# A change to a kernel

A Trainium2 kernel in raw Bass. Each change is traced through the code before it is run; then its result is given, and at the end why.

## The inputs

From the reference program:

~~~python
D_MODEL = 1024
BATCH = 1
SEQ = 512
DEPTH = 1
DEC_BATCH = 8
DEC_SEQ = 8
PAST_LEN = 4096
PAGE_SIZE = 128
D_INNER = 2 * D_MODEL
SSD_HEAD_DIM = 64
SSD_HEADS = D_INNER // SSD_HEAD_DIM
SSD_GROUPS = 4
HEADS_PER_GROUP = SSD_HEADS // SSD_GROUPS
D_STATE = 128
D_CONV = 4
CONV_DIM = D_INNER + 2 * SSD_GROUPS * D_STATE
SSD_CHUNK = 128
MLA_HEADS = 8
Q_LORA = D_MODEL // 4
KV_LORA = D_MODEL // 4
QK_NOPE = 128
ROPE_DIM = 64
V_HEAD = 128
ROPE_THETA = 10000.0
ATTN_SCALE = (QK_NOPE + ROPE_DIM) ** -0.5
Q_BLOCK = 128
N_EXPERTS = 32
TOP_K = 4
D_FF = D_MODEL
SWIGLU_ALPHA = 1.702
SWIGLU_LIMIT = 7.0
MOE_BLOCK = 128
DN_ALPHA = (2 * DEPTH) ** 0.25
DN_BETA = (8 * DEPTH) ** -0.25
LN_EPS = 1e-5
RMS_EPS = 1e-6
IN_SIZES = (Q_LORA, KV_LORA, ROPE_DIM, D_INNER, CONV_DIM, SSD_HEADS, D_MODEL, D_MODEL)
IN_SPLITS = tuple(int(s) for s in np.cumsum(IN_SIZES)[:-1])
D_IN_TOTAL = int(sum(IN_SIZES))
kernel_name = 'hybrid_ssd_mla_moe_deepnorm_step'
~~~

The reference program's inputs, by name, type and shape:

~~~text
x_prompt: float32 [1, 512, 1024]
x_sample: float32 [8, 8, 1024]
cache_kv_latent: float32 [1, 320, 128, 256]
cache_k_rope: float32 [1, 320, 128, 64]
state_ssm: float32 [1, 8, 32, 64, 128]
state_conv: float32 [1, 8, 3, 3072]
page_table: int32 [8, 32]
w_in: float32 [1, 1024, 7776]
ssd_conv_w: float32 [1, 4, 3072]
ssd_conv_b: float32 [1, 3072]
ssd_dt_bias: float32 [1, 32]
ssd_a_log: float32 [1, 32]
ssd_d: float32 [1, 32]
ssd_norm_g: float32 [1, 2048]
mla_q_norm_g: float32 [1, 256]
w_q_b: float32 [1, 256, 1536]
mla_kv_norm_g: float32 [1, 256]
w_kv_b: float32 [1, 256, 2048]
w_branch_a: float32 [1, 2048, 1024]
w_branch_b: float32 [1, 1024, 1024]
w_out: float32 [1, 1024, 1024]
ln1_g: float32 [1, 1024]
ln1_b: float32 [1, 1024]
router_w: float32 [1, 1024, 32]
router_b: float32 [1, 32]
exp_w_gu: float32 [1, 32, 1024, 2048]
exp_b_gu: float32 [1, 32, 2048]
exp_w_down: float32 [1, 32, 1024, 1024]
exp_b_down: float32 [1, 32, 1024]
ln2_g: float32 [1, 1024]
ln2_b: float32 [1, 1024]
~~~

## The kernel

This version passes the check below. Parts that the changes do not touch are left out, as marked.

~~~python
import math
from contextlib import ExitStack, contextmanager
import numpy as np
import concourse.bass as bass
from concourse import mybir
F32 = mybir.dt.float32
F32R = mybir.dt.float32r
I32 = mybir.dt.int32
U32 = mybir.dt.uint32
ALU = mybir.AluOpType
ACT = mybir.ActivationFunctionType
AX = mybir.AxisListType.X
P = 128
D = 1024
SEQ = 512
NSEQ, TS = 8, 8
NS = NSEQ * TS
T = SEQ + NS
NT = 5
ROWS = [P, P, P, P, NS]
KD = D // P
# ... lines 22 to 24 left out
HEADS, NOPE, ROPE, VH = 8, 128, 64, 128
QL = KVL = 256
QH = NOPE + ROPE
DI = 2048
G, HG, PD, NST = 4, 8, 64, 128
SH = G * HG
GW = HG * PD
# ... lines 32 to 49 left out
C_Q, C_KV, C_KR, C_Z = 0, QL, QL + KVL, QL + KVL + ROPE
C_X = C_Z + DI
C_DT = C_X + CONV
C_GA = C_DT + SH
# ... lines 54 to 123 left out
def signals(nc, stage):
    made = []
    def make(name):
        made.append(nc.alloc_semaphore(f"{stage}_{name}"))
        return made[-1]
    yield make
    nc.clear_and_free_semaphores(made)
    nc.all_engine_barrier()
def token_dram(prompt, sample, i):
    return prompt[P * i:P * (i + 1), :] if i < NT - 1 else sample
def stage_latents(nc, io, sb):
# ... lines 135 to 137 left out
    with ExitStack() as ctx:
        sem = ctx.enter_context(signals(nc, "latents"))
        buf = lambda n, s: ctx.enter_context(nc.sbuf_tensor(n, s, F32))
# ... lines 141 to 151 left out
        banks = ctx.enter_context(nc.psum_tensor("banks", [P, 8, 512], F32))
        page_in, paged, next_in = sem("page_in"), sem("paged"), sem("next_in")
        const_in, dt_in, g_in = sem("const_in"), sem("dt_in"), sem("g_in")
        w_in_ = [sem(f"w_in{c}") for c in range(CHUNKS)]
# ... lines 156 to 162 left out
        with nc.Block() as block:
            @block.sync
            def _(sp):
# ... lines 166 to 169 left out
                for c in range(CHUNKS):
                    ks = slice(PER_CHUNK * c, PER_CHUNK * (c + 1))
                    sp.dma_start(w_all[:, ks, 0:C_Z], w_view[:, ks, 0:C_Z]).then_inc(w_in_[c], 16)
                    if c == 0:
                        sp.dma_start(w_all[:, :, C_Z:N_ALL], w_view[:, :, C_DT:C_GA]).then_inc(dt_in, 16)
# ... lines 175 to 324 left out
def stage_prompt_attention(nc, io, sb):
    with ExitStack() as ctx:
        sem = ctx.enter_context(signals(nc, "prompt_attention"))
        buf = lambda n, s: ctx.enter_context(nc.sbuf_tensor(n, s, F32))
# ... lines 329 to 343 left out
        banks = ctx.enter_context(nc.psum_tensor("banks2", [P, 8, 512], F32))
# ... lines 345 to 355 left out
        with nc.Block() as block:
# ... lines 357 to 456 left out
            def _(act):
# ... lines 458 to 474 left out
                for a in range(2):
                    act.activation(kr_hi[a * ROPE:(a + 1) * ROPE], sb.krT[:, 0:SEQ], ACT.Copy).then_inc(kr_high, 1)
# ... lines 477 to 502 left out
            def _(dve):
# ... lines 504 to 533 left out
                for a in range(2):
                    dve.tensor_tensor(kr_lo[a * ROPE:(a + 1) * ROPE], sb.krT[:, 0:SEQ], kr_hi[0:ROPE].bitcast(F32), ALU.subtract).then_inc(kr_low, 1)
# ... lines 536 to 563 left out
def stage_sample_attention(nc, io, sb):
# ... lines 565 to 572 left out
    with ExitStack() as ctx:
        sem = ctx.enter_context(signals(nc, "sample_attention"))
        buf = lambda n, s: ctx.enter_context(nc.sbuf_tensor(n, s, F32))
# ... lines 576 to 605 left out
        banks = ctx.enter_context(nc.psum_tensor("banks3", [P, 8, 512], F32))
# ... lines 607 to 610 left out
        p_ready, p_out = [sem("p_ready0"), sem("p_ready1")], [sem("p_out0"), sem("p_out1")]
# ... lines 612 to 614 left out
        summed, merged, shifted, weighed, o_turned, ol_out, val_in = (sem(n) for n in (
# ... lines 616 to 618 left out
        with nc.Block() as block:
# ... lines 620 to 647 left out
            def _(pe):
# ... lines 649 to 655 left out
                def turn(n):
                    b, half = step(n)
                    pe.wait_ge(expd, n + 1)
                    for g in range(2):
                        if n >= 1:
                            pe.wait_ge(p_out[g], n)
# ... lines 662 to 685 left out
                def values(n):
# ... lines 687 to 689 left out
                    for k in range(BLK):
                        if k % 4 == 0:
                            pe.wait_ge(p_out[k // 4], n + 1)
# ... lines 693 to 713 left out
            def _(act):
                def copies(n):
# ... lines 716 to 718 left out
                    for g in range(2):
                        act.wait_ge(p_ready[g], n + 1)
                        act.activation(probT[:, n % 2, 4 * g:4 * g + 4, :], banks[:, 4 + g, :].rearrange("p (k n) -> p k n", k=4),
                                       ACT.Copy).then_inc(p_out[g], 1)
# ... lines 723 to 741 left out
                act.wait_ge(merged, 3)
                act.activation(share[:], share[:], ACT.Exp).then_inc(merged, 1)
                act.wait_ge(merged, 8)
# ... lines 745 to 752 left out
            def _(dve):
# ... lines 754 to 819 left out
                ins.then_inc(merged, 1)
                dve.wait_ge(merged, 1)
                dve.tensor_tensor(top[:, :, 0:1], stat[:, :, 0:1], other[:, :, 0:1], ALU.min).then_inc(merged, 1)
                dve.wait_ge(merged, 2)
                dve.tensor_tensor(share[:, :, 0:1], top[:, :, 0:1], stat[:, :, 0:1], ALU.subtract)
                dve.tensor_tensor(share[:, :, 1:2], top[:, :, 0:1], other[:, :, 0:1], ALU.subtract).then_inc(merged, 1)
                dve.wait_ge(merged, 4)
                dve.tensor_tensor(share2[:, :, 0:1], share[:, :, 0:1], stat[:, :, 1:2], ALU.mult)
                dve.tensor_tensor(share2[:, :, 1:2], share[:, :, 1:2], other[:, :, 1:2], ALU.mult).then_inc(merged, 1)
                dve.wait_ge(merged, 5)
                dve.tensor_tensor(top[:, :, 1:2], share2[:, :, 0:1], share2[:, :, 1:2], ALU.add).then_inc(merged, 1)
                dve.wait_ge(merged, 6)
                dve.reciprocal(top[:, :, 1:2], top[:, :, 1:2]).then_inc(merged, 1)
                dve.wait_ge(merged, 7)
                dve.tensor_tensor(share2[:, :, 0:1], share[:, :, 0:1], top[:, :, 1:2], ALU.mult).then_inc(merged, 1)
                dve.wait_ge(merged, 8)
# ... lines 836 to 845 left out
def stage_merge(nc, io, sb, gate_col, w, x_of, nk, tag):
    with ExitStack() as ctx:
        sem = ctx.enter_context(signals(nc, "merge" + tag))
        buf = lambda n, s, d=F32: ctx.enter_context(nc.sbuf_tensor(n + tag, s, d))
        ns = nk
        w_raw = buf("w_raw", [P, KD + ns, P])
        w_hi, w_lo = buf("w_mhi", [P, 2, KD + ns, P], F32R), buf("w_mlo", [P, 2, KD + ns, P], F32R)
        x_hi, x_lo = buf("x_mhi", [P, KD, T], F32R), buf("x_mlo", [P, KD, T], F32R)
        y_hi, y_lo = buf("y_mhi", [P, nk, T], F32R), buf("y_mlo", [P, nk, T], F32R)
        sig = buf("sig", [P, 2, T])
        banks = ctx.enter_context(nc.psum_tensor("banks" + tag, [P, 8, 512], F32))
        w_in_, y_w_in, gate_low = sem("w_in"), sem("y_w_in"), sem("gate_low")
        gate_high = sem("gate_high")
        w_high, w_low, t_high, t_low = sem("w_high"), sem("w_low"), sem("t_high"), sem("t_low")
        o_ready, o_out = sem("o_ready"), sem("o_out")
        gate_ready, y_ready, sig_out, prod_out = sem("gate_ready"), sem("y_ready"), sem("sig_out"), sem("prod_out")
# ... lines 862 to 865 left out
        with nc.Block() as block:
            @block.sync
            def _(sp):
                for m in range(n_m):
                    if m >= 1:
                        sp.wait_ge(w_low, m)
                    sp.dma_start(w_raw[:, 0:KD, :], gate_view[:, :, gate_col + m * P:gate_col + (m + 1) * P]).then_inc(w_in_, 16)
                    sp.dma_start(w_raw[:, KD:KD + ns, :], w_view[:, :, m * P:(m + 1) * P]).then_inc(y_w_in, 16)
            @block.tensor
            def _(pe):
# ... lines 876 to 893 left out
                for m in range(n_m):
# ... lines 895 to 897 left out
                    else:
                        pe.wait_ge(w_low, m + 1)
                    if m >= 2:
                        pe.wait_ge(sig_out, m - 1)
                        pe.wait_ge(prod_out, m - 1)
                    products(m, 0, KD, x_hi, x_lo, b).then_inc(gate_ready, 1)
                    if m == 0:
                        pe.wait_ge(w_low, 1)
                    products(m, KD, nk, y_hi, y_lo, b + 2).then_inc(y_ready, 1)
            @block.scalar
            def _(act):
                def high(m):
# ... lines 910 to 913 left out
                    act.activation(w_hi[:, m % 2], w_raw[:], ACT.Copy).then_inc(w_high, 1)
# ... lines 915 to 917 left out
                act.activation(w_hi[:, 0, 0:KD], w_raw[:, 0:KD], ACT.Copy).then_inc(gate_high, 1)
                act.wait_ge(y_w_in, 16)
                act.activation(w_hi[:, 0, KD:KD + ns], w_raw[:, KD:KD + ns], ACT.Copy).then_inc(w_high, 1)
# ... lines 921 to 924 left out
                for m in range(n_m):
# ... lines 926 to 929 left out
                    if m >= 2:
                        act.wait_ge(prod_out, m - 1)
                    act.activation(sig[:, m % 2, :].rearrange("p (a n) -> p a n", a=2), banks[:, b:b + 2, 0:H2], ACT.Sigmoid).then_inc(sig_out, 1)
            @block.vector
            def _(dve):
                def low(m):
                    dve.wait_ge(w_high, m + 1)
                    dve.tensor_tensor(w_lo[:, m % 2], w_raw[:], w_hi[:, m % 2].bitcast(F32), ALU.subtract).then_inc(w_low, 1)
# ... lines 938 to 941 left out
                for j in range(KD):
                    tile_low(j)
                    dve.wait_ge(o_ready, j + 1)
                    dve.tensor_copy(sb.oT[:, j, SEQ:T], banks[:, 4 + j % 4, 0:NS]).then_inc(o_out, 1)
                dve.wait_ge(gate_high, 1)
                dve.tensor_tensor(w_lo[:, 0, 0:KD], w_raw[:, 0:KD], w_hi[:, 0, 0:KD].bitcast(F32), ALU.subtract).then_inc(gate_low, 1)
                dve.wait_ge(w_high, 1)
                dve.tensor_tensor(w_lo[:, 0, KD:KD + ns], w_raw[:, KD:KD + ns], w_hi[:, 0, KD:KD + ns].bitcast(F32), ALU.subtract).then_inc(w_low, 1)
# ... lines 950 to 952 left out
                for m in range(n_m):
                    b = 4 * (m % 2)
                    if 1 <= m < n_m - 1:
                        low(m + 1)
                    dve.wait_ge(y_ready, m + 1)
# ... lines 958 to 993 stand in the diff
                    p, m = divmod(u, NM)
                    pe.wait_ge(w_low, u + 1)
                    if 4 <= u < NM + 4:
                        pe.wait_ge(sig_out, u - 3)
                    elif u >= NM + 4:
                        pe.wait_ge(prod_out, u - NM - 3)
                    for k in range(KD):
# ... lines 1001 to 1003 left out
                        for wp, parts in ((w_hi, (hi_of(t), lo_of(t))), (w_lo, (hi_of(t),))):
                            for n, part in enumerate(parts):
                                for piece in range(2):
                                    mm = pe.matmul(bank_of(u)[:, piece], wp[:, u % NW, k, :], part[:, piece * H2:(piece + 1) * H2],
                                                   start=(k == 0 and wp is w_hi and n == 0), stop=(k == KD - 1 and wp is w_lo))
                    mm.then_inc(w_used, 1)
            @block.scalar
            def _(act):
                def high(u):
                    act.wait_ge(raw_in[u % NR], 16 * (u // NR + 1))
                    if u >= NW:
                        act.wait_ge(w_used, u - NW + 1)
                    act.activation(w_hi[:, u % NW], w_raw[:, u % NR], ACT.Copy).then_inc(w_high, 1)
                def tile_high(t):
                    if t == 2 * KD:
                        act.wait_ge(w_used, NM)
# ... lines 1020 to 1026 stand in the diff
                    if u % NM < 4 and u < 2 * NM:
                        for j in range(2):
                            tile_high(KD * (u // NM + 1) + 2 * (u % NM) + j)
                    if u + NW < NU:
                        high(u + NW)
                    if u < NM:
                        act.wait_ge(w_used, u + 1)
                        act.activation(in_two(sig[:, u, :]), bank_of(u), ACT.Sigmoid).then_inc(sig_out, 1)
            @block.vector
            def _(dve):
                def low(u):
                    dve.wait_ge(w_high, u + 1)
# ... lines 1039 to 1048 stand in the diff
                    if u % NM < 4 and u < 2 * NM:
                        for j in range(2):
                            tile_low(KD * (u // NM + 1) + 2 * (u % NM) + j)
                    if u + NW < NU:
                        low(u + NW)
                    if u >= NM:
                        v, m = u - NM, u % NM
                        dve.wait_ge(w_used, u + 1)
# ... lines 1057 to 1065 stand in the diff
    LP = SEQ + KC - 1
    LS = TS + KC - 1
    with ExitStack() as ctx:
        sem = ctx.enter_context(signals(nc, "conv"))
        buf = lambda n, s: ctx.enter_context(nc.sbuf_tensor(n, s, F32))
        CW = 256
        NC = CONV // CW
        w = buf("w_x", [P, KD, CW])
        w_hi, w_lo = (ctx.enter_context(nc.sbuf_tensor(n, [P, 2, KD, CW], F32R)) for n in ("wx_hi", "wx_lo"))
        x_hi, x_lo = (ctx.enter_context(nc.sbuf_tensor(n, [P, KD, T], F32R)) for n in ("xc_hi", "xc_lo"))
        small = buf("small", [NR, CONV])
        smallT = buf("smallT", [P, NCT, NR])
        pre = buf("pre", [P, 3, LP + NSEQ * LS])
        acc = buf("acc", [P, 2, T])
        lastT = buf("lastT", [P, NCT, NO])
        last = small[0:NO, :]
        banks = ctx.enter_context(nc.psum_tensor("banks5", [P, 8, 512], F32))
        small_in, w_in_, first_in = sem("small_in"), sem("w_x_in"), [sem("first_in0"), sem("first_in1")]
        first_high, first_low = sem("first_high"), sem("first_low")
        x_high, x_low, w_high, w_low = sem("x_high"), sem("x_low"), sem("w_high"), sem("w_low")
# ... lines 1086 to 1090 left out
        w_view = io.w_in.rearrange("(k p) n -> p k n", p=P)
        sample = lambda slot: pre[:, slot, LP:].rearrange("p (b t) -> p b t", b=NSEQ)
        with nc.Block() as block:
            @block.sync
            def _(sp):
# ... lines 1096 to 1099 left out
                sp.dma_start(small[B0:NR, :], io.conv_b).then_inc(small_in, 16)
                for c in range(1, NC):
                    sp.wait_ge(w_low, c)
# ... lines 1103 to 1111 left out
            def _(pe):
# ... lines 1113 to 1116 left out
                for m in range(NCT):
                    c, b, at = m // 2, 2 * (m % 3), (m % 2) * P
                    if m >= 1:
                        pe.wait_ge(w_low, c + 1)
# ... lines 1121 to 1140 left out
            def _(act):
# ... lines 1142 to 1144 left out
                def high(c):
# ... lines 1146 to 1148 left out
                    act.activation(w_hi[:, c % 2], w[:], ACT.Copy).then_inc(w_high, 1)
                for k in range(KD):
                    act.activation(x_hi[:, k, :], sb.xT[:, k, :], ACT.Copy).then_inc(x_high, 1)
                for j in range(2):
                    act.wait_ge(first_in[j], 16)
                    act.activation(w_hi[:, 0, 4 * j:4 * j + 4], w[:, 4 * j:4 * j + 4], ACT.Copy).then_inc(first_high, 1)
# ... lines 1155 to 1172 left out
            def _(dve):
                def low(c):
                    dve.wait_ge(w_high, c + 1)
                    dve.tensor_tensor(w_lo[:, c % 2], w[:], w_hi[:, c % 2].bitcast(F32), ALU.subtract).then_inc(w_low, 1)
                for k in range(KD):
                    dve.wait_ge(x_high, k + 1)
                    dve.tensor_tensor(x_lo[:, k, :], sb.xT[:, k, :], x_hi[:, k, :].bitcast(F32), ALU.subtract).then_inc(x_low, 1)
                for j in range(2):
                    dve.wait_ge(first_high, j + 1)
                    dve.tensor_tensor(w_lo[:, 0, 4 * j:4 * j + 4], w[:, 4 * j:4 * j + 4], w_hi[:, 0, 4 * j:4 * j + 4].bitcast(F32), ALU.subtract).then_inc(first_low, 1)
                dve.wait_ge(first_low, 2)
                dve.sem_inc(w_low, 1)
# ... lines 1185 to 1187 left out
                dve.tensor_copy(smallT[:, PER:NCT, :], banks[:, 7, 0:(NCT - PER) * NR].rearrange("p (m r) -> p m r", m=NCT - PER)).then_inc(small_out, 1)
                dve.wait_ge(small_out, 1)
                dve.wait_ge(zeroed, 1)
                for m in range(NCT):
# ... lines 1192 to 1201 left out
                    ap, as_ = acc[:, m % 2, 0:SEQ], acc[:, m % 2, SEQ:T].rearrange("p (b t) -> p b t", b=NSEQ)
                    for k in range(KC):
                        wk = smallT[:, m, W0 + k:W0 + k + 1]
                        xp, xs = pre[:, s, k:k + SEQ], sample(s)[:, :, k:k + TS]
# ... lines 1206 to 1214 left out
                    dve.tensor_copy(lastT[:, m, 0:KC - 1], pre[:, s, SEQ:LP])
                    dve.tensor_copy(lastT[:, m, KC - 1:NO].rearrange("p (b k) -> p b k", b=NSEQ), sample(s)[:, :, TS:LS]).then_inc(kept, 1)
                for u in range(NCT // 4):
                    dve.wait_ge(last_ready, u + 1)
                    dve.tensor_copy(last[:, u * 512:(u + 1) * 512], banks[0:NO, u, :]).then_inc(last_out, 1)
def stage_ssd(nc, io, sb):
    with ExitStack() as ctx:
# ... lines 1222 to 1234 stand in the diff
        cb = buf("cb", [P, P])
        dec = buf("dec", [P, 3, HG, P])
        xdt, xend, xd = buf("xdt", [P, 2, GW]), buf("xend", [P, 2, GW]), buf("xd", [P, 2, GW])
        y = buf("y", [P, 2, GW])
        off = buf("off", [P, GW])
        zs = buf("zs", [P, GW])
        junk = zs
        ssq = buf("ssq6", [P, 2])
        stT = buf("stT", [NST, GW])
# ... lines 1244 to 1257 stand in the diff
        scaled, of_seq, z_ready, z_out, y_ready, y_step, gated, squared, rooted, inverse, normed = (sem(n) for n in (
            "x_scaled", "of_seq", "z_ready", "z_out", "y_ready", "y_step", "gated", "squared6", "rooted6", "inverse", "normed6"))
        yt_ready, yt_out, st_ready, st_step, st_new = (sem(n) for n in ("yt_ready", "yt_out", "st_ready", "st_step", "st_new"))
        hT_ready, hT_out, hT_out2, off_part, fin_ready, fin_out, hs_ready, hs_out = (sem(n) for n in (
            "hT_ready", "hT_out", "hT_out2", "off_part", "fin_ready", "fin_out", "hs_ready", "hs_out"))
# ... lines 1263 to 1267 left out
        z_view = io.w_in.rearrange("(k p) n -> p k n", p=P)
        tri = lambda i, n: K[0:n, K_TRI:K_TRI + n] if i < 4 else K[0:n, K_BTRI:K_BTRI + n]
        with nc.Block() as block:
            @block.sync
            def _(sp):
# ... lines 1273 to 1279 stand in the diff
                        sp.dma_start(h0[:, q], io.ssm[:, at:at + P, :].rearrange("b p n -> p b n")).then_inc(h_in, 16)
                def decays(k):
                    g, i = unit(k)
                    n = ROWS[i]
                    at = i * SH + g * HG
# ... lines 1285 to 1291 stand in the diff
                        sp.dma_start(io.o_ssms[:, at:at + P, :].rearrange("b p n -> p b n"), h0[:, q]).then_inc(h_out, 16)
                def norm_gains(g):
                    sp.dma_start(gn[:, g % 2], io.gn[:, g * GW:(g + 1) * GW].broadcast_to((P, GW))).then_inc(gn_in[g % 2], 16)
                z_weights(0)
                sp.wait_ge(rows_out, 1)
# ... lines 1297 to 1305 left out
                for k in range(N):
# ... lines 1307 to 1310 left out
                    if i == NT - 1:
                        new_states(g)
                        if g + 1 < G:
                            sp.wait_ge(h_out, 64 * (g + 1))
                            old_states(g + 1)
                    if i == 0 and 1 <= g < G - 1:
                        sp.wait_ge(z_ready, NT * g)
# ... lines 1318 to 1325 stand in the diff
                pool.wait_ge(vec_in, 48)
                for k in range(N):
                    g, i = unit(k)
                    n = ROWS[i]
                    pool.wait_ge(xs_out, k + 1)
# ... lines 1331 to 1337 left out
                    if i == NT - 1:
                        if g >= 1:
                            pool.wait_ge(st_ready, NT * g)
                        pool.tensor_tensor(c_of.rearrange("p (a b) x -> p a b x", a=2),
                                           sb.xbcT[:, 20 + g, SEQ:T].rearrange("p (a x) -> p a x", a=2).unsqueeze(2).broadcast_to((P, 2, 4, 32)),
# ... lines 1343 to 1345 left out
                        pool.tensor_tensor(b_of[:], b_t[0:NS, k % 2, :].unsqueeze(1).broadcast_to((NS, 4, NST)),
                                           K[0:NS, K_BMOD:K_BMOD + 4].unsqueeze(2).broadcast_to((NS, 4, NST)), ALU.mult).then_inc(of_seq, 1)
                        pool.wait_ge(e_out, g + 1)
                        for j in range(4):
                            pool.wait_ge(hT_ready, 4 * g + j + 1)
                            for b in (j, j + 4):
                                ins = pool.tensor_tensor(h0[:, :, b, :], h0[:, :, b, :], e_seq[:, :, b:b + 1].broadcast_to((P, 4, NST)), ALU.mult)
                            ins.then_inc(aged, 1)
            @block.tensor
            def _(pe):
# ... lines 1356 to 1391 left out
                def gate(k):
                    g, i = unit(k)
                    n = ROWS[i]
                    pe.wait_ge(wz_in[g % 2], 16 * (g // 2 + 1))
                    if k >= 1:
                        pe.wait_ge(z_out, k)
# ... lines 1398 to 1409 stand in the diff
                    n = ROWS[i]
                    at = slice(P * i, P * i + n)
                    pe.wait_ge(w_out, k + 1)
                    pe.wait_ge(scaled, k + 1)
                    if k >= 1:
# ... lines 1415 to 1417 left out
                    if i < NT - 1:
# ... lines 1419 to 1422 left out
                        pe.matmul(banks[0:NST, 6, :], b_t[0:n, k % 2, :], xend[0:n, k % 2, :], start=True, stop=True).then_inc(st_ready, 1)
# ... lines 1424 to 1428 left out
                    pe.wait_ge(h_in, 64 * (g + 1))
                    pe.wait_ge(of_seq, g + 1)
                    def turn_states(j):
                        if j == 0 and g >= 1:
                            pe.wait_ge(hs_out, 8 * g)
                        elif j == 1:
                            pe.wait_ge(fin_out, g + 1)
# ... lines 1436 to 1439 left out
                        for a, b in enumerate((j, j + 4)):
                            for q in range(4):
                                mm = pe.transpose(banks[:, (2, 6)[j % 2] + a, q * P:(q + 1) * P], h0[:, q, b, :], K[:, K_ID:K_ID + P])
# ... lines 1443 to 1494 left out
            def _(act):
# ... lines 1496 to 1509 left out
                for k in range(N + 2):
# ... lines 1511 to 1519 left out
                    if 1 <= k <= N:
# ... lines 1521 to 1523 left out
                        act.wait_ge(z_ready, j + 1)
                        if j >= 1:
                            act.wait_ge(gated, j)
                        if i == NT - 1:
                            for c in range(2):
                                ins = act.activation(zs[0:n, c * (GW // 2):(c + 1) * (GW // 2)], banks[64 * c:64 * (c + 1), 7, 0:GW // 2], ACT.Silu)
# ... lines 1530 to 1538 left out
                                       ACT.Copy).then_inc(yt_out, 1)
                    if 1 <= k <= N:
                        j = k - 1
                        g, i = unit(j)
                        n = ROWS[i]
                        if i == NT - 1:
# ... lines 1545 to 1551 stand in the diff
                                    act.wait_ge(off_part, 3 * g + m - 1)
                                elif g >= 1:
                                    act.wait_ge(y_ready, NT * g)
                                act.activation(h0T[:, 2 * (m % 2), :], banks[:, (2, 6)[m % 2], :], ACT.Copy).then_inc(hT_out, 1)
                        act.wait_ge(gated, j + 1)
# ... lines 1557 to 1562 left out
            def _(dve):
# ... lines 1564 to 1611 left out
                for k in range(N + 1):
# ... lines 1613 to 1637 left out
                    if k >= 1:
# ... lines 1639 to 1675 left out
                        dve.tensor_scalar(ssq[0:n, 1:2], ssq[0:n, 0:1], 1.0 / GW, RMS_EPS, ALU.mult, ALU.add).then_inc(mean_ready, 1)
# ... lines 1677 to 1687 left out
def expert_room(sb, w_more):
    room = sb.mergedT[:].rearrange("p k t -> p (k t)")
# ... lines 1690 to 1699 left out
def stage_choose(nc, io, sb):
    with ExitStack() as ctx:
        sem = ctx.enter_context(signals(nc, "choose"))
        buf = lambda n, s, d=F32: ctx.enter_context(nc.sbuf_tensor(n, s, d))
        K = sb.const
        h, w_raw, w_hi, w_lo = sb.h, sb.w_raw, sb.w_hi, sb.w_lo
        room = sb.xT[:].rearrange("p k t -> p (k t)")
# ... lines 1707 to 1720 left out
        flag, pos, over, before = buf("flag", [E, 4]), buf("pos", [E, 4]), buf("over", [E, 2]), buf("before", [E, 2])
# ... lines 1722 to 1729 left out
        banks = ctx.enter_context(nc.psum_tensor("banks7", [P, 8, 512], F32))
        w_in_, first_in = [sem(f"w_in{q}") for q in range(4)], [sem(f"first_in{s}") for s in range(AHEAD)]
# ... lines 1732 to 1745 left out
        with nc.Block() as block:
            @block.sync
            def _(sp):
                for q in range(4):
                    sp.dma_start(w_raw[q], io.wo[2 * P * q:2 * P * (q + 1), :].rearrange("(c p) n -> p c n", p=P)).then_inc(w_in_[q], 16)
                for i in range(NT):
                    sp.dma_start(h[0:ROWS[i], i, :], token_dram(io.xp, io.xs, i)).then_inc(x_in, 16)
                sp.dma_start(g_b, io.g1.broadcast_to((P, D))).then_inc(gb_in, 16)
                sp.dma_start(b_b, io.b1.broadcast_to((P, D))).then_inc(gb_in, 16)
                sp.dma_start(wr[:], io.wr.rearrange("(k p) n -> p k n", p=P)).then_inc(wr_in, 16)
                sp.dma_start(br[:], io.br.broadcast_to((P, E))).then_inc(wr_in, 16)
                for p0 in (0, E):
                    sp.dma_start(b_raw[p0:p0 + E, 0:2 * FF], io.bgu).then_inc(b_in, 16)
                    sp.dma_start(b_raw[p0:p0 + E, 2 * FF:3 * D], io.bdn).then_inc(b_in, 16)
# ... lines 1760 to 1763 left out
                for rows in (io.y_sum, io.h_rows):
                    sp.dma_start(rows[T:T + P].rearrange("r (q n) -> r q n", n=ZW),
                                 zero.unsqueeze(1).broadcast_to((P, D // ZW, ZW))).then_inc(cleared, 16)
                for s in range(AHEAD):
                    sp.wait_ge(wo_low, s + 1)
                    sp.dma_start(w_raw[s], weight_slot(io, 0, s)).then_inc(first_in[s], 16)
# ... lines 1770 to 1779 left out
            def _(pool):
# ... lines 1781 to 1783 left out
                pool.tensor_scalar(empty[:, :, 0], K[0:E, K_IOTA:K_IOTA + P], float(T), None, ALU.add).then_inc(zeroed, 1)
                pool.wait_ge(zeroed, 3)
                pool.wait_ge(wo_low, 4)
                pool.tensor_copy(sb.b_all[2 * E:P], K[2 * E:P, K_STRICT:K_STRICT + 1].broadcast_to((P - 2 * E, 3 * D))).then_inc(b_low, 1)
# ... lines 1788 to 1886 left out
            def _(act):
                def merged_high(i):
                    n = ROWS[i]
                    act.activation(part_of(i)[0][:, :, 0:n], sb.mergedT[:, :, P * i:P * i + n], ACT.Copy).then_inc(m_high, 1)
                def out_high(q):
                    act.wait_ge(w_in_[q], 16)
                    act.activation(w_hi[:, q], w_raw[q], ACT.Copy).then_inc(wo_high, 1)
                def expert_high(s):
                    act.wait_ge(first_in[s], 16)
                    act.activation(w_hi[:, s], w_raw[s], ACT.Copy).then_inc(exp_high, 1)
# ... lines 1897 to 1946 left out
            def _(dve):
# ... lines 1948 to 1952 left out
                def merged_low(i):
# ... lines 1954 to 1956 left out
                    dve.tensor_tensor(lo[:, :, 0:n], sb.mergedT[:, :, P * i:P * i + n], hi[:, :, 0:n].bitcast(F32), ALU.subtract).then_inc(m_low, 1)
                def out_low(q):
                    dve.wait_ge(wo_high, q + 1)
                    dve.tensor_tensor(w_lo[:, q], w_raw[q], w_hi[:, q].bitcast(F32), ALU.subtract).then_inc(wo_low, 1)
# ... lines 1961 to 2001 left out
                dve.tensor_tensor(w_lo[:, 0], w_raw[0], w_hi[:, 0].bitcast(F32), ALU.subtract).then_inc(exp_low, 1)
# ... lines 2003 to 2088 left out
def stage_experts_combine(nc, io, sb):
    NW = 12
# ... lines 2091 to 2093 left out
    with ExitStack() as ctx:
        sem = ctx.enter_context(signals(nc, "experts"))
        buf = lambda n, s, d=F32: ctx.enter_context(nc.sbuf_tensor(n, s, d))
        K = sb.const
        room = sb.xT[:].rearrange("p k t -> p (k t)")
        w_hi, w_lo = sb.w_hi, sb.w_lo
# ... lines 2100 to 2103 left out
        banks = ctx.enter_context(nc.psum_tensor("banks9", [P, 8, 512], F32))
        from_row, to_row, gate_row = buf("from_row", [P, 2, 1], I32), buf("to_row", [P, 2, 1], I32), buf("gate_row", [P, 2, 1])
        w_in_ = [sem(f"w_in{s}") for s in range(NW)]
# ... lines 2107 to 2131 left out
        def wait_low(eng, it, s):
            eng.wait_ge(lo_ready, it * NW + (NW + s + 1))
# ... lines 2134 to 2155 left out
        with nc.Block() as block:
            @block.sync
            def _(sp):
                def load(e, it, s, par):
                    if s < NRAW:
                        wait_low(sp, it - 1, s - NRAW + NW)
# ... lines 2162 to 2183 left out
                sp.dma_start(g_b, io.g2.broadcast_to((P, D))).then_inc(gain_in, 16)
                sp.dma_start(b_b, io.b2.broadcast_to((P, D))).then_inc(gain_in, 16)
# ... lines 2186 to 2246 left out
            def _(pe):
# ... lines 2248 to 2298 left out
                pe.sem_inc(w_used, NW)
# ... lines 2300 to 2317 left out
            def _(act):
                def high(it, s, par):
                    act.wait_ge(w_in_[s], it * 16 + 16)
                    act.wait_ge(w_used, it * NW + s + 1 + NW - NHI)
                    act.activation(w_hi[:, s % NHI], raw(s, par), ACT.Copy).then_inc(hi_ready, 1)
# ... lines 2323 to 2329 left out
                def run(it, par):
# ... lines 2331 to 2346 left out
                    act.wait_ge(w_used, it * NW + 2 * NW)
# ... lines 2348 to 2363 left out
            def _(dve):
                def low(it, s, par):
                    dve.wait_ge(hi_ready, it * NW + s + 1)
                    dve.tensor_tensor(w_lo[:, s % NHI], raw(s, par), w_hi[:, s % NHI].bitcast(F32), ALU.subtract).then_inc(lo_ready, 1)
# ... lines 2368 to 2400 left out
                dve.sem_inc(lo_ready, NW + 1)
# ... lines 2402 to 2437 left out
def program(nc, io):
    with ExitStack() as ctx:
        buf = lambda n, s: ctx.enter_context(nc.sbuf_tensor(n, s, F32))
        sb = Tensors()
        sb.const, sb.xT, sb.dt = buf("const", [P, K_W]), buf("xT", [P, KD, T]), buf("dt", [P, NT, SH])
        sb.mergedT = buf("mergedT", [P, KD, T])
        with ExitStack() as att:
            abuf = lambda n, s: att.enter_context(nc.sbuf_tensor(n, s, F32))
            sb.cT = abuf("cT", [P, 2, T])
            sb.krT = abuf("krT", [ROPE, T])
            sb.oT = abuf("oT", [P, HEADS, T])
# ... lines 2449 to 2451 left out
            sb.olS = sb.mergedT[:].rearrange("p k t -> p (k t)")[:, 0:2 * HEADS * NS].rearrange("p (r h n) -> p r h n", r=2, h=HEADS)
            sb.c_new = sb.mergedT[0:NS].rearrange("p k t -> p (k t)")[:, KD * T - KVL:KD * T]
            sb.page_rows = att.enter_context(nc.sbuf_tensor("page_rows", [P, NSEQ, 4], I32))
            with ExitStack() as hold:
                sb.rows_ahead = hold.enter_context(nc.sbuf_tensor("rows_ahead", [P, AHEAD_UNITS, BLK, KVL], F32))
                sb.rots_ahead = hold.enter_context(nc.sbuf_tensor("rots_ahead", [P, AHEAD_UNITS, BLK, ROPE], F32))
                with ExitStack() as own:
                    obuf = lambda n, s: own.enter_context(nc.sbuf_tensor(n, s, F32))
# ... lines 2460 to 2462 left out
                    sb.qnT = obuf("qnT", [P, 2, T])
                    sb.wq = obuf("wq", [P, 2, HEADS * QH])
                    stage_latents(nc, io, sb)
                    stage_prompt_attention(nc, io, sb)
                stage_sample_attention(nc, io, sb)
            stage_merge(nc, io, sb, C_GB, io.wb, lambda k: sb.oT[:, k, :], HEADS, "_b")
        with ExitStack() as scan:
# ... lines 2470 to 2477 stand in the diff
            sb.slot = mbuf("slot", [P, NT, TOPK], I32)
            sb.tok = mbuf("tok", [P, ITEMS + 2, 2])
            sb.item_expert = mbuf("item_expert", [1, ITEMS + 2], I32)
            sb.item_slot = mbuf("item_slot", [1, NOVF + 2], I32)
            sb.n_over = mbuf("n_over", [1, 1], I32)
            sb.pair = mbuf("pair", [P, NT * TOPK, 2])
            sb.w_more = mbuf("w_raw", [P, NRAW - 2, 2, FF])
            sb.w_raw = expert_room(sb, sb.w_more)
            sb.b_all = mbuf("b_all", [P, 3 * D], F32R)[:]
            sb.w_hi, sb.w_lo = mbuf("w_hi", [P, 4, 2, FF], F32R), mbuf("w_lo", [P, 4, 2, FF], F32R)
# ... lines 2488 to 2490 left out
_INS = {'x_prompt': None, 'x_sample': None, 'cache_kv_latent': None, 'cache_k_rope': None, 'state_ssm': None,
        'state_conv': None, 'page_table': None, 'w_in': None, 'ssd_conv_w': None, 'ssd_conv_b': None,
# ... lines 2493 to 2496 left out
_OUTS = [(1, SEQ, D), (NSEQ, TS, D), (1, 1, SEQ, KVL), (1, 1, SEQ, ROPE), (1, 1, SH, PD, NST), (1, 1, KC - 1, CONV),
         (1, NSEQ, TS, KVL), (1, NSEQ, TS, ROPE), (1, NSEQ, SH, PD, NST), (1, NSEQ, KC - 1, CONV)]
# ... lines 2499 to 2501 left out
    io = Tensors()
    io.xp = i['x_prompt'][0]
    io.xs = i['x_sample'].rearrange("b t d -> (b t) d")
    io.cache_c = i['cache_kv_latent'][0]
    io.cache_r = i['cache_k_rope'][0]
    io.ssm = i['state_ssm'][0].rearrange("b h p n -> b (h p) n")
    io.conv = i['state_conv'][0].rearrange("b k c -> (b k) c")
    io.pages = i['page_table']
    io.w_in = i['w_in'][0]
    io.conv_w = i['ssd_conv_w'][0]
    io.conv_b = i['ssd_conv_b']
    io.dt_bias = i['ssd_dt_bias']
    io.a_log = i['ssd_a_log']
    io.d_skip = i['ssd_d']
    io.gn = i['ssd_norm_g']
    io.gq = i['mla_q_norm_g']
    io.wq = i['w_q_b'][0]
    io.gkv = i['mla_kv_norm_g']
    io.wkv = i['w_kv_b'][0]
    io.wa = i['w_branch_a'][0]
    io.wb = i['w_branch_b'][0]
    io.wo = i['w_out'][0]
    io.g1 = i['ln1_g']
    io.b1 = i['ln1_b']
    io.wr = i['router_w'][0]
    io.br = i['router_b']
    io.wgu = i['exp_w_gu'][0]
    io.bgu = i['exp_b_gu'][0]
    io.wdn = i['exp_w_down'][0]
    io.bdn = i['exp_b_down'][0]
    io.g2 = i['ln2_g']
    io.b2 = i['ln2_b']
    io.consts = i['consts']
    io.rope = i['rope']
    io.o_yp = outs[0][0]
    io.o_ys = outs[1].rearrange("b t d -> (b t) d")
    io.o_cp = outs[2][0, 0]
    io.o_krp = outs[3][0, 0]
    io.o_ssmp = outs[4][0, 0].rearrange("h p n -> (h p) n")
    io.o_convp = outs[5][0, 0]
    io.o_cs = outs[6][0].rearrange("b t d -> (b t) d")
    io.o_krs = outs[7][0].rearrange("b t d -> (b t) d")
    io.o_ssms = outs[8][0].rearrange("b h p n -> b (h p) n")
    io.o_convs = outs[9][0].rearrange("b k c -> (b k) c")
    io.h_rows = scratch("h_rows", (T + P, D))
    io.slots = scratch("slots", (NEMPTY + P, 2))
    io.q_rows = scratch("q_rows", (NSEQ, 32, (KVL + ROPE) // 32, HEADS * TS))
    io.acs_rows = scratch("acs_rows", (NT * SH, P))
    io.y_sum = scratch("y_sum", (T + P, D))
# ... lines 2551 to 2565 left out
~~~

## The check

Each version is built for the chip and then run in the instruction-level simulator with its race detector on. The run must end, and the outputs must be finite and agree with the reference within bounds. A version can fail by a data race, a semaphore race, a deadlock, NaN or inf, wrong values, a read of memory that it has not written, or a refusal by the build. The simulator fills memory that was never written with NaN and refuses most reads of bytes that still belong to an earlier tile.

## Change 1, to the kernel above

~~~diff
--- before.py
+++ after.py
@@ -958,36 +958,40 @@
                     dve.wait_ge(sig_out, m + 1)
                     dve.tensor_tensor(sb.mergedT[:, m, :].rearrange("p (a n) -> p a n", a=2), banks[:, b + 2:b + 4, 0:H2],
                                       sig[:, m % 2, :].rearrange("p (a n) -> p a n", a=2), ALU.mult).then_inc(prod_out, 1)
-def stage_merge_a(nc, io, sb):
+def merge_room(sb):
+    room = sb.wz0[:].rearrange("p k n -> p (k n)")
+    W = 2 * KD * P
+    return room[:, 0:W].rearrange("p (r k n) -> p r k n", r=2, k=KD), room[:, W:W + T]
+def merge_view(io, u):
+    p, m = divmod(u, D // P)
+    view = [io.w_in[:, C_GA:C_GA + D], io.wa[0:D, :], io.wa[D:2 * D, :]][p]
+    return view.rearrange("(k p) n -> p k n", p=P)[:, :, m * P:(m + 1) * P]
+def stage_merge_a(nc, io, sb, sem):
     NR, NW = 2, 2
     NM = D // P
     with ExitStack() as ctx:
-        sem = ctx.enter_context(signals(nc, "merge_a"))
         buf = lambda n, s, d=F32: ctx.enter_context(nc.sbuf_tensor(n, s, d))
-        part_hi, part_lo = buf("part_hi_a", [P, 2, KD, T], F32R), buf("part_lo_a", [P, 2, KD, T], F32R)
-        w_raw = buf("w_raw_a", [P, NR, KD, P])
+        late_lo = buf("late_lo_a", [P, KD, T], F32R)
+        w_raw, prod = merge_room(sb)
+        part_hi, part_lo = buf("part_hi_a", [P, 2, KD, T], F32R), buf("part_lo_a", [P, KD, T], F32R)
         w_hi, w_lo = buf("w_mhi_a", [P, NW, KD, P], F32R), buf("w_mlo_a", [P, NW, KD, P], F32R)
-        prod = buf("prod_a", [P, T])
         sig = sb.xbcT[:, DI // P:NCT, :]
         banks = ctx.enter_context(nc.psum_tensor("banks_a", [P, 8, 512], F32))
-        raw_in = [sem(f"raw_in{r}") for r in range(NR)]
+        raw_in = sb.raw_in
         w_high, w_low, w_used = sem("w_high"), sem("w_low"), sem("w_used")
         t_high, t_low, sig_out, prod_out, merged = sem("t_high"), sem("t_low"), sem("sig_out"), sem("prod_out"), sem("merged")
         NU = 3 * NM
-        views = [io.w_in[:, C_GA:C_GA + D], io.wa[0:D, :], io.wa[D:2 * D, :]]
         source = lambda t: sb.xT[:, t, :] if t < KD else sb.yT[:, t - KD, :]
         hi_of = lambda t: part_hi[:, t // KD % 2, t % KD, :]
-        lo_of = lambda t: part_lo[:, t // KD % 2, t % KD, :]
+        lo_of = lambda t: (late_lo if t // KD % 2 else part_lo)[:, t % KD, :]
         bank_of = lambda u: banks[:, 2 * (u % 4):2 * (u % 4) + 2, 0:H2]
         in_two = lambda t: t.rearrange("p (a n) -> p a n", a=2)
         with nc.Block() as block:
             @block.sync
             def _(sp):
-                for u in range(NU):
-                    p, m = divmod(u, NM)
-                    if u >= NR:
-                        sp.wait_ge(w_low, u - NR + 1)
-                    sp.dma_start(w_raw[:, u % NR], views[p].rearrange("(k p) n -> p k n", p=P)[:, :, m * P:(m + 1) * P]).then_inc(raw_in[u % NR], 16)
+                for u in range(NR, NU):
+                    sp.wait_ge(w_low, u - NR + 1)
+                    sp.dma_start(w_raw[:, u % NR], merge_view(io, u)).then_inc(raw_in[u % NR], 16)
             @block.tensor
             def _(pe):
                 for u in range(NU):
@@ -1020,7 +1024,7 @@
                     act.activation(hi_of(t), source(t), ACT.Copy).then_inc(t_high, 1)
                 for t in range(KD):
                     tile_high(t)
-                    if t == 4:
+                    if t == 0:
                         high(0)
                 high(1)
                 for u in range(NU):
@@ -1039,10 +1043,13 @@
                     dve.tensor_tensor(w_lo[:, u % NW], w_raw[:, u % NR], w_hi[:, u % NW].bitcast(F32), ALU.subtract).then_inc(w_low, 1)
                 def tile_low(t):
                     dve.wait_ge(t_high, t + 1)
+                    if t == KD:
+                        dve.wait_ge(sb.p_out, 16 * G)
+                        dve.wait_ge(sb.h_out, 64 * G)
                     dve.tensor_tensor(lo_of(t), source(t), hi_of(t).bitcast(F32), ALU.subtract).then_inc(t_low, 1)
                 for t in range(KD):
                     tile_low(t)
-                    if t == 4:
+                    if t == 0:
                         low(0)
                 low(1)
                 for u in range(NU):
@@ -1057,9 +1064,9 @@
                         dve.wait_ge(sig_out, m + 1)
                         if v >= 1:
                             dve.wait_ge(merged, v)
-                        dve.tensor_tensor(in_two(prod[:]), bank_of(u), in_two(sig[:, m, :]), ALU.mult).then_inc(prod_out, 1)
+                        dve.tensor_tensor(in_two(prod), bank_of(u), in_two(sig[:, m, :]), ALU.mult).then_inc(prod_out, 1)
                         dve.wait_ge(prod_out, v + 1)
-                        dve.tensor_tensor(sb.mergedT[:, m, :], sb.mergedT[:, m, :], prod[:], ALU.add).then_inc(merged, 1)
+                        dve.tensor_tensor(sb.mergedT[:, m, :], sb.mergedT[:, m, :], prod, ALU.add).then_inc(merged, 1)
 def stage_conv(nc, io, sb):
     NR = NSEQ * (KC - 1) + KC + 1
     NO = (KC - 1) * (1 + NSEQ)
@@ -1222,13 +1229,15 @@
         sem = ctx.enter_context(signals(nc, "ssd"))
         buf = lambda n, s: ctx.enter_context(nc.sbuf_tensor(n, s, F32))
         K = sb.const
+        states = buf("states", [P, 4 * (NSEQ + 1) * NST])
+        wz = (sb.wz0, buf("wz1", [P, KD, GW]))
+        m_raw, _ = merge_room(sb)
         dt_b, a_b, d_b = buf("dt_b", [P, SH]), buf("a_b", [P, SH]), buf("d_b", [P, SH])
         gn = buf("gn", [P, 2, GW])
         t1, t23 = buf("t1", [P, NT, SH]), buf("t23", [P, 2 * NT * SH])
         t2, t3 = (t23[:, NT * SH * j:NT * SH * (j + 1)].rearrange("p (i h) -> p i h", i=NT) for j in range(2))
         dta, acs, aend, e_acs, w_end, e_end = (buf(n, [P, NT, SH]) for n in ("dta", "acs", "aend", "e_acs", "w_end", "e_end"))
-        wz = buf("wz", [P, 2, KD, GW])
-        h0 = buf("h0", [P, 4, NSEQ, NST])
+        h0 = states[:, 0:4 * NSEQ * NST].rearrange("p (q b n) -> p q b n", q=4, b=NSEQ)
         h0T = buf("h0T", [NST, 4, GW])
         xs_t = buf("xs_t", [P, 2, GW])
         b_t = buf("b_t", [P, 2, NST])
@@ -1244,14 +1253,14 @@
         c_of = t23[:, 0:NSEQ * 32].rearrange("p (b x) -> p b x", b=NSEQ)
         b_of = buf("b_of", [NS, 4, NST])
         e_seq = t1[:, 0, 0:4 * NSEQ].rearrange("p (q b) -> p q b", q=4)
-        st_out = buf("st_out", [P, 4, NST])
+        st_out = states[:, 4 * NSEQ * NST:4 * (NSEQ + 1) * NST].rearrange("p (q n) -> p q n", q=4)
         acsT = st_out[:, 0:2, :]
         banks = ctx.enter_context(nc.psum_tensor("banks6", [P, 8, 512], F32))
         N = G * NT
         NEW_BANK = (2, 5, 5, 2)
         unit = lambda k: divmod(k, NT)
         vec_in, wz_in = sem("vec_in"), [sem("wz_in0"), sem("wz_in1")]
-        h_in, h_out, p_out = sem("h_in"), sem("h_stored"), sem("p_stored")
+        h_in, h_out, p_out = sem("h_in"), sb.h_out, sb.p_out
         prep_v, prep_a, sums_ready, sums_out = sem("prep_v"), sem("prep_a"), sem("sums_ready"), sem("sums_out")
         xs_ready, xs_out, cb_ready, cb_out, seg_out, dec_out, w_out = (sem(n) for n in (
             "xs_ready", "xs_out", "cb_ready", "cb_out", "seg_out", "dec_out", "w_out"))
@@ -1273,7 +1282,7 @@
                 for t, src in ((dt_b, io.dt_bias), (a_b, io.a_log), (d_b, io.d_skip)):
                     sp.dma_start(t[:], src.broadcast_to((P, SH))).then_inc(vec_in, 16)
                 def z_weights(g):
-                    sp.dma_start(wz[:, g % 2], z_view[:, :, C_Z + g * GW:C_Z + (g + 1) * GW]).then_inc(wz_in[g % 2], 16)
+                    sp.dma_start(wz[g % 2][:], z_view[:, :, C_Z + g * GW:C_Z + (g + 1) * GW]).then_inc(wz_in[g % 2], 16)
                 def old_states(g):
                     for q in range(4):
                         at = g * GW + q * P
@@ -1285,7 +1294,7 @@
                     sp.dma_start(dec[0:n, k % 3, :, 0:n], io.acs_rows[at:at + HG, 0:n].unsqueeze(0).broadcast_to((n, HG, n))).then_inc(dec_in[k % 3], 16)
                 def new_states(g):
                     sp.wait_ge(fin_out, g + 1)
-                    sp.dma_start(io.o_ssmp[g * GW:(g + 1) * GW, :].rearrange("(q p) n -> p q n", p=P), st_out[:]).then_inc(p_out, 16)
+                    sp.dma_start(io.o_ssmp[g * GW:(g + 1) * GW, :].rearrange("(q p) n -> p q n", p=P), st_out).then_inc(p_out, 16)
                     sp.wait_ge(hs_out, 8 * (g + 1))
                     for q in range(4):
                         at = g * GW + q * P
@@ -1318,8 +1327,10 @@
                         z_weights(g + 1)
                         sp.wait_ge(normed, NT * g)
                         norm_gains(g + 1)
-                sp.wait_ge(p_out, 16 * G)
-                sp.wait_ge(h_out, 64 * G)
+                    if i == 0 and g == G - 1:
+                        sp.wait_ge(z_ready, NT * g)
+                        for u in range(2):
+                            sp.dma_start(m_raw[:, u], merge_view(io, u)).then_inc(sb.raw_in[u], 16)
             @block.gpsimd
             def _(pool):
                 pool.wait_ge(prep_v, 9)
@@ -1398,12 +1409,12 @@
                     if i == NT - 1:
                         for q in range(KD):
                             for c in range(2):
-                                mm = pe.matmul(banks[64 * c:64 * (c + 1), 7, 0:GW // 2], sb.xT[:, q, SEQ:T], wz[:, g % 2, q, c * (GW // 2):(c + 1) * (GW // 2)],
+                                mm = pe.matmul(banks[64 * c:64 * (c + 1), 7, 0:GW // 2], sb.xT[:, q, SEQ:T], wz[g % 2][:, q, c * (GW // 2):(c + 1) * (GW // 2)],
                                                start=(q == 0), stop=(q == KD - 1))
                         mm.then_inc(z_ready, 1)
                         return
                     for q in range(KD):
-                        mm = pe.matmul(banks[0:n, 7, :], sb.xT[:, q, P * i:P * i + n], wz[:, g % 2, q, :], start=(q == 0), stop=(q == KD - 1))
+                        mm = pe.matmul(banks[0:n, 7, :], sb.xT[:, q, P * i:P * i + n], wz[g % 2][:, q, :], start=(q == 0), stop=(q == KD - 1))
                     mm.then_inc(z_ready, 1)
                 def outputs(k):
                     g, i = unit(k)
@@ -1545,7 +1556,7 @@
                             act.wait_ge(fin_ready, g + 1)
                             if g >= 1:
                                 act.wait_ge(p_out, 16 * g)
-                            act.activation(st_out[:].rearrange("p q n -> p (q n)"), banks[:, 6, :], ACT.Copy).then_inc(fin_out, 1)
+                            act.activation(st_out.rearrange("p q n -> p (q n)"), banks[:, 6, :], ACT.Copy).then_inc(fin_out, 1)
                             for m in range(4):
                                 act.wait_ge(hT_ready, 4 * g + m + 1)
                                 if m >= 2:
@@ -2470,8 +2481,12 @@
             sb.xbcT = scan.enter_context(nc.sbuf_tensor("xbcT", [P, NCT, T], F32))
             sb.yT = sb.xbcT[:, 0:DI // P, :]
             stage_conv(nc, io, sb)
+            sem = scan.enter_context(signals(nc, "scan"))
+            sb.h_out, sb.p_out = sem("h_stored"), sem("p_stored")
+            sb.raw_in = [sem(f"raw_in{r}") for r in range(2)]
+            sb.wz0 = scan.enter_context(nc.sbuf_tensor("wz0", [P, KD, GW], F32))
             stage_ssd(nc, io, sb)
-            stage_merge_a(nc, io, sb)
+            stage_merge_a(nc, io, sb, sem)
         with ExitStack() as moe:
             mbuf = lambda n, s, d=F32: moe.enter_context(nc.sbuf_tensor(n, s, d))
             sb.h = mbuf("h", [P, NT, D])
~~~

### Trace

1. The diff in order.
- New `merge_room`: views of `wz0`, floats 0:2048 as `w_raw`, 2048:2624 as `prod`. New `merge_view`: DRAM slices for unit u.
- `stage_merge_a`: takes `sem`, drops its own `signals`; first allocation is `late_lo` [P,8,576]; `part_lo` drops to one slot; `raw_in` comes from `sb`; SP loads start at u=2.
- ACT/DVE: unit 0 weight split moves from t=4 to t=0. `tile_low(8)` waits `p_out` 64 and `h_out` 256. `prod` becomes an access pattern.
- `stage_ssd`: `states` is first and holds `h0` and `st_out`; `wz` is a tuple; `h_out`, `p_out` come from `sb`; SP loses its two final waits and gains a prefetch at g=3, i=0.
- `program`: `signals(nc, "scan")` and `wz0` live across both stages.

2. Names and build. `sb.h_out`, `sb.p_out`, `sb.raw_in` and `sb.wz0` are set before `stage_ssd`. `merge_room(sb)` inside it finds `wz0`. `st_out` and `h0` are now access patterns; printed uses such as `h0[:, q]`, `h0[:, q, b, :]`, `st_out.rearrange` and `st_out[:, 0:2, :]` index them legally, and `st_out[:]` and `prod[:]` are replaced. The three printed uses of `wz` are converted. `merge_view` gives [128, 8, 128], the shape of `m_raw[:, u]`. Dtypes stay F32 for the raw data and F32R for `late_lo`, as `part_lo` had.

3. Space. `stage_ssd`: `wz` 32768 = 16384 + 16384; `h0` 16384 + `st_out` 2048 = 18432 = `states`. No growth. `stage_merge_a`: before, 36864·2 + 8192·3 + 2304 = 100608 bytes. After, with `wz0`: 16384 + 18432 + 36864 + 18432 + 16384 = 106496. Growth is 5888. The stage sits on `const`, `xT`, `dt`, `mergedT`, `xbcT`, and so does `stage_conv`, which needs 8192 + 2·16384 + 2·18432 + 12288 (`small`) + 2784 (`smallT`, 24·29·4) + 7236 (`pre`, 3·603·4) + 4608 + 2592 = 107332. That already fits on the same base, so 106496 fits.

4. Can the prefetch overwrite `wz0` while PE still reads it? `wz[0]` serves g=0 and g=2. The prefetch sits at g=3, i=0 behind `sp.wait_ge(z_ready, NT * g)`, 15. `gate(k)` increments `z_ready` on its last matmul, so 15 covers k=0..14, ending g=2. The Trainium skill's tensor-engine page says matmuls complete in program order, so the last one's increment covers the others. Group 3 reads `wz1`. Loads of `wz0` after that? `z_weights(g + 1)` runs in the loop for g=1 (slot 0) and g=2 (slot 1) only. The g=2 load landed before PE passed `wz_in[0]` 32. Ordered.

5. Can SP block for ever at k=15? It waits `z_ready` ≥ 15, while earlier at k=10 it waits `z_ready` and then `normed` ≥ 10, a stronger point of the same pipeline at the same phase. Before it at k=14 come `new_states(2)`, the `h_out` wait of 192 and `old_states(3)`, the same order as at k=4 and k=9. Lines 1307 to 1310 are left out, but the loads issued by k=5 or 10 let `normed` reach 5 or 10, and at k=15 only the weaker condition is asked. No cycle shows.

6. The removed final waits. SP no longer waits `p_out` 64 and `h_out` 256, so the last `o_ssmp` store and the four `o_ssms` stores of group 3 may still read `states` when `stage_merge_a` starts. Who reuses those bytes? `states` is the first SBUF allocation of `stage_ssd`, after `wz0`; `late_lo` is the first of `stage_merge_a`, at the same stack point. Sizes: 4·9·128·4 = 18432 and 8·576·4 = 18432. `late_lo` covers exactly `states`; `part_hi` begins where `dt_b`'s predecessor `wz1` began.

7. When is `late_lo` first written? `lo_of(t)` picks it when `t // KD % 2` is 1: t=8..15. t=0..7 and 16..23 go to `part_lo`. DVE calls `tile_low(8)` at u=0, and there `dve.wait_ge(sb.p_out, 16 * G)` (64) and `dve.wait_ge(sb.h_out, 64 * G)` (256) come before the subtract. Four `p_out` stores make 64; sixteen `h_out` stores make 256, so both are full totals. The skill's DMA page says only the full increment means the transfer is done; a full total leaves no store open. t=9..15 follow on DVE. Before that no instruction touches these bytes.

8. Other memory reused with a DMA open: `wz1`, `dec` and `gn` loads are awaited by their consumers in the ssd stage; the only transfers left over are the stores of `states` and the two prefetches into `wz0`, which stays allocated.

9. `part_lo` with one slot: t=16 overwrites tile 0. ACT's `tile_high(16)` waits `w_used` ≥ 8, all units of pass 0, and DVE's `tile_low(16)` waits `t_high` 17. Pass 1 reads `late_lo`. PE's pass 0 reads are finished, so no overlap.

10. `w_raw` ring. Units 0, 1 bring `raw_in[0]`, `raw_in[1]` to 16. `high(0)` waits `raw_in[0]` 16. SP at u=2 waits `w_low` 1 (unit 0 split), then loads slot 0, taking it to 32; `high(2)` waits 32. Last, u=23 waits `w_low` 22, unit 21, slot 1. Each increment follows the wait on the previous one, so no two transfers of a slot share a pending wait.

11. `prod` at floats 2048..2623 is disjoint from 0..2047. Its bytes last held g=2 weights, read before `z_ready` 15. DVE writes it, waits `prod_out`, reads it, and the next write waits `merged`.

12. Unit 0 at t=0: ACT does tile 0, then `high(0)`; DVE does `tile_low(0)`, then `low(0)` on `w_high` 1. Both queues hold the same order; `high(0)` needs only a prefetch issued earlier. No cycle.

13. Semaphore lifetimes. The ssd clear lists only ssd semaphores; `h_out`, `p_out`, `raw_in` belong to "scan" and survive. Merge semaphores are made after the ssd clear and barrier. The scan clear follows the merge block, when DVE has met the full `h_out` and `p_out` totals and ACT all `raw_in` values. `wz0` is freed just before it with no transfer open.

14. Weighing: no fault follows from the printed lines. The riskiest access is DVE's write of `late_lo` over stores still reading `states`, and the waits in `tile_low` at `t == KD`, with equal 18432-byte extents, close it. A residual doubt is how the allocator and block end treat transfers crossing the stage. The forecast is a pass.

Verdict before the run: it passes the check (chance of passing: 85 in 100).

### Result

The version passed the check. It also gave the right result on a Trainium2 chip.

## Why change 1 passed

A near version read memory that it had not written, or went out of bounds:

~~~text
RuntimeError: Attempt to read data for sbuf tensor w_raw_a (id: 124) accessed memory that's potentially conflicting with
  - wz0 (line 1227, 
~~~

From that version to this one (the hunks that bear on the fault; one other is left out):

~~~diff
--- before.py
+++ after.py
@@ -959,4 +959,8 @@
                     dve.tensor_tensor(sb.mergedT[:, m, :].rearrange("p (a n) -> p a n", a=2), banks[:, b + 2:b + 4, 0:H2],
                                       sig[:, m % 2, :].rearrange("p (a n) -> p a n", a=2), ALU.mult).then_inc(prod_out, 1)
+def merge_room(sb):
+    room = sb.wz0[:].rearrange("p k n -> p (k n)")
+    W = 2 * KD * P
+    return room[:, 0:W].rearrange("p (r k n) -> p r k n", r=2, k=KD), room[:, W:W + T]
 def merge_view(io, u):
     p, m = divmod(u, D // P)
@@ -968,9 +972,8 @@
     with ExitStack() as ctx:
         buf = lambda n, s, d=F32: ctx.enter_context(nc.sbuf_tensor(n, s, d))
-        w_raw, w_hi = buf("w_raw_a", [P, NR, KD, P]), buf("w_mhi_a", [P, NW, KD, P], F32R)
         late_lo = buf("late_lo_a", [P, KD, T], F32R)
+        w_raw, prod = merge_room(sb)
         part_hi, part_lo = buf("part_hi_a", [P, 2, KD, T], F32R), buf("part_lo_a", [P, KD, T], F32R)
-        w_lo = buf("w_mlo_a", [P, NW, KD, P], F32R)
-        prod = buf("prod_a", [P, T])
+        w_hi, w_lo = buf("w_mhi_a", [P, NW, KD, P], F32R), buf("w_mlo_a", [P, NW, KD, P], F32R)
         sig = sb.xbcT[:, DI // P:NCT, :]
         banks = ctx.enter_context(nc.psum_tensor("banks_a", [P, 8, 512], F32))
@@ -1227,8 +1230,7 @@
         buf = lambda n, s: ctx.enter_context(nc.sbuf_tensor(n, s, F32))
         K = sb.const
-        wz0 = buf("wz0", [P, KD, GW])
         states = buf("states", [P, 4 * (NSEQ + 1) * NST])
-        wz = (wz0, buf("wz1", [P, KD, GW]))
-        m_raw = wz0[:].rearrange("p k n -> p (k n)")[:, 0:2 * KD * P].rearrange("p (r k n) -> p r k n", r=2, k=KD)
+        wz = (sb.wz0, buf("wz1", [P, KD, GW]))
+        m_raw, _ = merge_room(sb)
         dt_b, a_b, d_b = buf("dt_b", [P, SH]), buf("a_b", [P, SH]), buf("d_b", [P, SH])
         gn = buf("gn", [P, 2, GW])
@@ -2483,4 +2485,5 @@
             sb.h_out, sb.p_out = sem("h_stored"), sem("p_stored")
             sb.raw_in = [sem(f"raw_in{r}") for r in range(2)]
+            sb.wz0 = scan.enter_context(nc.sbuf_tensor("wz0", [P, KD, GW], F32))
             stage_ssd(nc, io, sb)
             stage_merge_a(nc, io, sb, sem)
~~~

The likeliest break was the weight prefetch that crosses the stage boundary. `stage_ssd` loads units 0 and 1 with `sp.dma_start(m_raw[:, u], merge_view(io, u))`, and `stage_merge_a` reads them, first in `high(0)`.

What keeps it right is `sb.wz0 = scan.enter_context(nc.sbuf_tensor("wz0", [P, KD, GW], F32))`: one tensor stays live through both stages, and `merge_room(sb)` gives writer and reader views of it.

In the near version `wz0` was allocated inside `stage_ssd`. The merge stage then allocated its own `w_raw_a` of 8192 bytes, apparently at the start of `wz0`'s 16384, and read data written under the old name. The message names `w_raw_a` in conflict with `wz0`. It does not name the instruction; unit 0's copy in `high(0)` is likely.

The deciding rule is the check's: most reads of bytes that still belong to an earlier tile are refused. The check's text and the message supply it. No chip run of the near version is shown.

The other crossing, `late_lo` over the open stores of `states`, is held by `dve.wait_ge(sb.p_out, 16 * G)` and `dve.wait_ge(sb.h_out, 64 * G)`. There the new tensor is written before it is read.

The trace in hindsight. The forecast was right. Steps 1, 2 and 8 came nearest to the deciding fact: `w_raw` is a view of `wz0`, which lives across both stages, is set before `stage_ssd` and "stays allocated". None says that the prefetched data must be read through the tensor that received it, and step 14 instead ranked the `late_lo` overwrite as riskiest. Steps 6 and 7 close that overwrite soundly: 18432 bytes on each side, full totals 64 and 256. Step 5 rested partly on lines 1307 to 1310, and step 8 on consumers that are partly left out. The result settles, for this version, step 14's doubt about transfers crossing the stage.

To carry over. When a prefetch is moved into an earlier stage, check that the later stage reads it through the same live tensor, not through a new allocation at the same address; and that the first write of any new tensor over bytes with stores still open is ordered after those stores, as the waits for their full totals do here.
